# A change to a kernel

A Trainium2 kernel in Tile. Each change is traced through the code before it is run; then its result is given, and at the end why.

## The inputs

From the reference program:

~~~python
D_MODEL = 1024
BATCH = 1
SEQ = 256
DEPTH = 2
GRID_W = 64
CTX_LEN = 256
MIX = D_MODEL
D_A = MIX // 2
D_B = MIX // 2
D_C = MIX // 2
D_D = MIX // 2
CONV_A = 31
CONV_B = 4
CONV_C = 3
PAD_A = (CONV_A // 2, CONV_A // 2)
PAD_B = (2, 1)
PAD_C = (1, 1)
LRU_BLOCK = 128
N_LRU_BLOCKS = D_B // LRU_BLOCK
LRU_C = 8.0
HEAD_DIM = 64
N_HEADS_D = D_D // HEAD_DIM
WIN_H = 8
WIN_W = 16
N_EXPERTS = 16
N_GROUPS = 4
EXPERTS_PER_GROUP = N_EXPERTS // N_GROUPS
TOP_K = 2
D_FF = 512
EPS = 1e-6
N_EVEN = (DEPTH + 1) // 2
N_ODD = DEPTH // 2
kernel_name = 'hybrid_conv_lru_shortconv_natten_moe_dit'
_drawn_inputs = setup_inputs
def setup_inputs(seed: int = 0) -> dict:
    key = jax.random.key(seed)
    ks = jax.random.split(key, 32)
    D = D_MODEL
    def nrm(k, shape, s):
        return jax.random.normal(k, shape, jnp.float32) * s
    a_base = jax.random.uniform(ks[17], (N_EVEN, 2, D_B), jnp.float32, 0.9, 0.999) ** (1.0 / LRU_C)
    b_lambda = jnp.log(a_base) - jnp.log1p(-a_base)
    return {
        'x': nrm(ks[0], (BATCH, SEQ, D), 1.0),
        'c': nrm(ks[1], (BATCH, D), 1.0),
        'ctx': nrm(ks[2], (BATCH, CTX_LEN, D), 1.0),
        'c_ctx': nrm(ks[3], (D,), 1.0),
        'ada_w': nrm(ks[4], (DEPTH, D, 6 * D), 0.5 * D ** -0.5),
        'ada_b': nrm(ks[5], (DEPTH, 6 * D), 0.01),
        'norm_mix_g': 1.0 + nrm(ks[6], (DEPTH, D), 0.05),
        'norm_ffn_g': 1.0 + nrm(ks[7], (DEPTH, D), 0.05),
        'w_out': nrm(ks[8], (DEPTH, MIX, D), MIX ** -0.5),
        'ab_w_in': nrm(ks[9], (N_EVEN, D, 2 * D_A + 2 * D_B), D ** -0.5),
        'a_dw_w': nrm(ks[10], (N_EVEN, CONV_A, D_A), CONV_A ** -0.5),
        'a_dw_b': nrm(ks[11], (N_EVEN, D_A), 0.01),
        'a_ln_g': 1.0 + nrm(ks[12], (N_EVEN, D_A), 0.05),
        'a_ln_b': nrm(ks[13], (N_EVEN, D_A), 0.01),
        'b_conv_w': nrm(ks[14], (N_EVEN, CONV_B, D_B), CONV_B ** -0.5),
        'b_conv_b': nrm(ks[15], (N_EVEN, D_B), 0.01),
        'b_gate_w': nrm(ks[16], (N_EVEN, 2, 2, N_LRU_BLOCKS, LRU_BLOCK, LRU_BLOCK), LRU_BLOCK ** -0.5),
        'b_gate_b': nrm(ks[18], (N_EVEN, 2, 2, D_B), 0.01),
        'b_lambda': b_lambda,
        'cd_w_in': nrm(ks[19], (N_ODD, D, 3 * D_C + 3 * D_D), D ** -0.5),
        'c_conv_w': nrm(ks[20], (N_ODD, CONV_C, D_C), CONV_C ** -0.5),
        'd_rpb': nrm(ks[21], (N_ODD, N_HEADS_D, 2 * WIN_H - 1, 2 * WIN_W - 1), 0.1),
        'router_w': nrm(ks[22], (D, N_EXPERTS), D ** -0.5),
        'router_bias': nrm(ks[23], (N_EXPERTS,), 0.01),
        'moe_w_gate': nrm(ks[24], (DEPTH, N_EXPERTS, D, D_FF), D ** -0.5),
        'moe_w_up': nrm(ks[25], (DEPTH, N_EXPERTS, D, D_FF), D ** -0.5),
        'moe_w_down': nrm(ks[26], (DEPTH, N_EXPERTS, D_FF, D), D_FF ** -0.5),
        'final_g': 1.0 + nrm(ks[27], (D,), 0.05),
    }
def setup_inputs(seed=0):
    import zlib
    import numpy as np
    out = dict(_drawn_inputs(seed))
    spreads = {}
    factors = {'a_dw_b': 8.0, 'a_ln_g': 4.336, 'a_ln_b': 8.0, 'b_gate_b': 24.83, 'd_rpb': 34.16}
    for name, (base, spread) in spreads.items():
        noise = np.random.default_rng([zlib.crc32(name.encode()), seed]).standard_normal(out[name].shape)
        drawn = base * np.exp(spread * noise) if base else spread * noise
        out[name] = __import__('jax').numpy.asarray(drawn.astype(out[name].dtype))
    for name, factor in factors.items():
        out[name] = (out[name] * factor).astype(out[name].dtype)
    return out
~~~

## The kernel

This version passes the check below. Parts that the changes do not touch are left out, as marked.

~~~python
from collections import deque
from contextlib import ExitStack, contextmanager
import concourse.bass as bass
from concourse import mybir
F32 = mybir.dt.float32
F32R = mybir.dt.float32r
BF = mybir.dt.bfloat16
I32 = mybir.dt.int32
AF = mybir.ActivationFunctionType
OP = mybir.AluOpType
AX = mybir.AxisListType
D = 1024
# ... lines 13 to 22 left out
RAWM0, RAWM1 = 1, 0
# ... lines 24 to 30 left out
DIAG = lambda n: n % 2
# ... lines 32 to 40 left out
POOL_TAPS = 0
PE_TAPS = 16
# ... lines 43 to 49 left out
PL_A, PL_B, PL_C = (), (), ()
# ... lines 51 to 57 left out
class Feeder:
    def __init__(self, tc, pool):
# ... lines 60 to 62 left out
        self.extra, self.n, self.ahead, self.only = None, 0, 3, False
        self.gate = self.extra2 = self.hl = None
        self.np, self.part = 0, []
        self.ada, self.na, self.ns, self.pool_lo = None, 0, 0, 0
    def add(self, src, inner, columns=False):
        self.todo.append((src, inner, columns))
# ... lines 69 to 78 left out
    def ada_tile(self):
        self.na += 1
        if not self.ada or self.na % (2 * self.ada[1]) >= self.ada[1]:
            return self.raw_tile(True)
        return self.ada[0].tile([128, 2048], F32, name="rawm", tag="rawm", bufs=self.ada[1])
    def load(self, n=99):
        limit = self.slots() if self.extra else 2
        while self.todo and len(self.loaded) < limit and n:
# ... lines 87 to 89 left out
            if self.gate is not None:
                self.nc.vector.tensor_copy(t[:, 0:1], self.last)
            dst = t.rearrange("p (k f) -> p k f", f=inner)
            if callable(src):
                src = src()
            if type(src) is tuple:
                for i, part in enumerate(src):
                    self.nc.sync.dma_start(dst[:, :, 128 * i:128 * i + 128], part)
            else:
                self.nc.sync.dma_start(dst, src)
            self.loaded.append((t, columns))
# ... lines 101 to 105 left out
    def one(self):
# ... lines 107 to 113 left out
        (t, columns), h = self.part.pop(0)
# ... lines 115 to 120 left out
        with self.tc.high_priority(offset=self.boost):
            nc.scalar.activation(h3, src, AF.Copy, scale=1.0 if self.gate is None else self.gate)
# ... lines 123 to 125 left out
        self.ready.append((hi, lo))
# ... lines 127 to 136 left out
def backbone_kernel(tc, x, c, ctx, c_ctx, ada_w, ada_b, norm_mix_g, norm_ffn_g, w_out,
                    ab_w_in, a_dw_w, a_dw_b, a_ln_g, a_ln_b, b_conv_w, b_conv_b, b_gate_w, b_gate_b, b_lambda,
                    cd_w_in, c_conv_w, d_rpb, router_w, router_bias, moe_w_gate, moe_w_up, moe_w_down, final_g,
# ... lines 140 to 146 left out
def _body(tc, nc, pool, psum, dram, a):
    dbg = a["dbg"] or {}
    V, S, G, T, Q = nc.vector, nc.scalar, nc.gpsimd, nc.tensor, nc.sync
    MARKS.clear()
    def mark(label, ins):
        MARKS.append((label, ins.ins.name))
    def dump(name, ap):
        if name in dbg:
            Q.dma_start(dbg[name], ap.bitcast(F32) if ap.dtype == F32R else ap)
    def dump_h(name):
        if name in dbg:
            Q.dma_start(dbg[name], H)
    def open_pool(name, side=None):
        cm = tc.tile_pool(name=name, bufs=1, reuse_waits="tile", **({"side": side} if side else {}))
        return cm, cm.__enter__()
    def close_pool(cm):
        cm.__exit__(None, None, None)
    XENG = {"V": V, "G": G}
    @contextmanager
    def in_order():
# ... lines 167 to 170 left out
        assert nc.cur_bb is cur
# ... lines 172 to 178 left out
    feed = Feeder(tc, pool)
    turns = [0, True]
    def bank(hold=False):
# ... lines 182 to 184 left out
    def tmp(n=512, dt=F32):
        return pool.tile([128, 512], dt, name="tmp", tag="tmp", bufs=NTMP)[:, :n]
    ident = pool.tile([128, 128], F32, name="ident")
    G.memset(ident, 0.0)
    G.affine_select(out=ident, in_=ident, pattern=[[-1, 128]], base=0, channel_multiplier=1,
                    compare_op=OP.not_equal, fill=1.0)
    CR = tmp()
    Q.dma_start(CR[0:8, :128], a["c"].rearrange("o (k p) -> (o k) p", p=128))
    Q.dma_start(CR[8:16, :128], a["c_ctx"].rearrange("(k p) -> k p", p=128))
    H = pool.tile([128, 4, D], F32, name="H")
    def load_h():
        for r, nm in enumerate(("x", "ctx")):
            Q.dma_start(H[:, 2 * r:2 * r + 2], a[nm][0].rearrange("(t p) d -> p t d", p=128))
# ... lines 198 to 201 left out
    PRa, PRb = tmp(), tmp()
    prow = {}
    def rows_of(dst, items):
        n = 0
        for name, ap in items:
            Q.dma_start(dst[n:n + ap.shape[0], :128], ap)
            prow[name] = n
            n += ap.shape[0]
    def tr(ap, o=1):
        return ap.rearrange("(k p) -> k p", p=128) if o == 1 else ap
    rows_of(PRa, (("gmix", a["norm_mix_g"].rearrange("l (k p) -> (l k) p", p=128)),
# ... lines 213 to 219 stand in the diff
                      ("a_ln_b", a["a_ln_b"].rearrange("o (k p) -> (o k) p", p=128)),
                      ("b_conv_w", a["b_conv_w"].rearrange("o t (k p) -> (o t k) p", p=128)),
                      ("b_conv_b", a["b_conv_b"].rearrange("o (k p) -> (o k) p", p=128)),
                      ("b_gate_b", a["b_gate_b"].rearrange("o d g (k p) -> (o d g k) p", p=128)),
# ... lines 224 to 231 stand in the diff
        Q.dma_start(RB, a["router_bias"].unsqueeze(0).broadcast_to([128, NE]))
    RW = pool.tile([128, 8, NE], F32, name="RW")
    RB = pool.tile([128, NE], F32, name="RB")
    RM_ = pool.tile([128, 2, 8, NE], F32, name="RWm")
    CB = pool.tile([128, 2, NE], F32, name="CB")
    def router_prep(layer):
        A = Am[layer]
        sh2 = pool.tile([128, 8, 2], F32, name="sh2", tag="sh2", bufs=1)
        for t in range(2):
            pt = bank()
            for kk in range(4):
                T.transpose(pt[:, 128 * kk:128 * kk + 128], A[:, t, 128 * kk:128 * kk + 128], ident)
            v = pt.rearrange("p (kk j r) -> p kk j r", kk=4, j=4)
            for j in range(2):
# ... lines 246 to 248 left out
                else:
                    for r in range(2):
                        V.tensor_tensor(RM_[:, r, ks], RW[:, ks], v[:, :, j, r:r + 1].broadcast_to([128, 4, NE]), OP.mult)
# ... lines 252 to 256 left out
        for r in range(2):
            T.matmul(pc[:, NE * r:NE * r + NE], ident[:2, r:r + 1].broadcast_to([2, 128]), cb2[:2], start=True, stop=True)
# ... lines 259 to 263 left out
    gsum = pool.tile([128, 32], F32, name="gsum")
    V.tensor_tensor(gsum, ident[:, 0:32], ident[:, 32:64], OP.add)
    V.tensor_tensor(gsum, gsum, ident[:, 64:96], OP.add)
    V.tensor_tensor(gsum, gsum, ident[:, 96:128], OP.add)
    def ada_unit(layer, t, i):
        s = feed.ada_tile()
        if t:
            src = a["ada_w"][layer, 128 * i:128 * i + 128, 2048 * t:2048 * (t + 1)]
            Q.dma_start(s, src)
        else:
            c0 = 1024 * (i % 2) + 256 * (i // 2)
            src = a["ada_w"][layer, :, c0:c0 + 256].rearrange("(k p) n -> p k n", p=128)
            Q.dma_start(s.rearrange("p (k f) -> p k f", f=256), src)
        return s
    Am = [pool.tile([128, 2, 512], F32, name=f"Am{l}") for l in range(2)]
    def row_params(layer):
        src = a["ada_b"][layer].rearrange("(t j n) -> j t n", t=3, j=4)
        for r in range(2):
            Q.dma_start(Am[layer][r::32], src[:, 1:3])
# ... lines 283 to 287 left out
    T.transpose(pc[:, :16], CR[:16, :128], ident[:16, :16])
# ... lines 289 to 294 left out
    class Ada:
        def __init__(self, layer, t):
            self.layer, self.t, self.k, self.pa, self.q, self.fin = layer, t, 0, None, deque(), None
        def load(self, n=1):
            for _ in range(n):
                k = self.k + len(self.q)
                if k < 8:
                    self.q.append(ada_unit(self.layer, self.t, k))
        def step(self, n=1):
            for _ in range(n):
# ... lines 305 to 314 left out
                else:
                    if self.pa is None:
# ... lines 317 to 319 left out
                if self.k == 8:
                    mark(f"ada{self.layer}{self.t}", r)
                    self.finish()
        def finish(self):
# ... lines 324 to 326 left out
            if t == 2:
                GF = tmp()
                for r in range(2):
                    Q.dma_start(GF[r:64:32], a["norm_ffn_g"][l].rearrange("(j n) -> j n", j=2))
# ... lines 331 to 335 left out
    def rstd(i, sq=None):
        sq = tmp() if sq is None else sq
        for nh in range(2):
            S.activation(sq, Hh(i, nh), AF.Square, accum_out=ss[:, 2 * i + nh:2 * i + nh + 1])
        r = rs[:, i:i + 1]
        G.tensor_tensor(r, ss[:, 2 * i:2 * i + 1], ss[:, 2 * i + 1:2 * i + 2], OP.add)
# ... lines 342 to 348 stand in the diff
    SHs = [pool.tile([128, 8, 2], F32, name=f"SH{l}") for l in range(2)]
    def channel_vectors(layer, s, i):
        pa = bank()
        for k in range(8):
            j = k % 4
            T.matmul(pa[32 * j:32 * j + 32, :256], condT[:, k], s[:, 256 * k:256 * k + 256], start=k < 4, stop=k >= 4)
        A0 = tmp(256)
        (V.tensor_copy if layer == 0 else S.copy)(A0, pa[:, :256])
        return lambda: channel_finish(layer, A0, i)
    def channel_finish(layer, A0, i):
        pt = bank()
        k0 = i - i % 2
        for c in range(2):
            r = T.matmul(pt[:, 2 * c:2 * c + 2], A0[:, 128 * c:128 * c + 128], gsum[:, 0:2], start=True, stop=True)
        bo = prow[f"ada_b{layer}"] + 8 * (i % 2) + k0
        b = PRT[:, bo:bo + 2].unsqueeze(2).broadcast_to([128, 2, 2])
        dst = (SCs if i % 2 else SHs)[layer][:, k0:k0 + 2]
        V.tensor_tensor(dst, pt[:, :4].rearrange("p (c r) -> p c r", c=2), b, OP.add)
        if i % 2:
            go = prow["gmix"] + 8 * layer + k0
            g = PRT[:, go:go + 2].unsqueeze(2).broadcast_to([128, 2, 2])
            V.scalar_tensor_tensor(dst, dst, 1.0, g, OP.add, OP.mult)
# ... lines 371 to 374 left out
    def proj_k(pt, nT, wp, k):
        whi, wlo = (w.rearrange("p (k f) -> p k f", f=128) for w in wp)
        xh, xl = xhl(nT, k)
        for m, (l, r) in enumerate(((whi[:, k], xh), (whi[:, k], xl), (wlo[:, k], xh))):
            ins = T.matmul(pt, l, r, start=k == 0 and m == 0, stop=k == 7 and m == 2)
        return ins
    def proj(nT, wp):
        pt = bank()
        for k in range(8):
            ins = proj_k(pt, nT, wp, k)
        mark("proj", ins)
        return pt
    def norm_T(layer, pl, ada=None, each=None):
        diag = tmp().rearrange("p (i c) -> p i c", i=4)
        for i in range(4):
            rstd(i)
            V.tensor_scalar(diag[:, i], ident, rs[:, i:i + 1], None, OP.mult)
        SC, SH = SCs[layer], SHs[layer]
        nT = [pl.tile([128, 2048], F32R, name="nT", tag="nT", bufs=4) for _ in range(4)]
        for k in range(8):
            if ada and k % 2 == 0:
                ada.step(2)
            pt = bank()
            for i in range(4):
                T.matmul(pt[:, 128 * i:128 * i + 128], Hi(i)[:, 128 * k:128 * k + 128], diag[:, i], start=True, stop=True)
            t = tmp()
            for r in range(2):
# ... lines 402 to 404 left out
                else:
                    S.activation(t[:, hs], pt[:, hs], AF.Identity, scale=SC[:, k, r:r + 1], bias=SH[:, k, r:r + 1])
            hi, lo = xhl(nT, k)
            S.activation(hi, t, AF.Copy)
# ... lines 409 to 415 left out
    def split_to(dst_hi, dst_lo, src, eng=G):
        S.activation(dst_hi, src, AF.Copy)
        eng.tensor_tensor(dst_lo, src, dst_hi.bitcast(F32), OP.subtract)
    pp = bank()
    T.transpose(pp[:, :48], PRa[:48, :128], ident[:48, :48])
    V.tensor_copy(PRT[:, :48], pp[:, :48])
# ... lines 422 to 425 left out
    def vg_unit(g):
        feed.add(tuple(abw[:, :, 512 * b + 128 * g:512 * b + 128 * g + 128] for b in range(2)), 256, True)
    def half_unit(b):
        for h in range(2):
            feed.add(abw[:, :, 512 * b + 256 * h:512 * b + 256 * h + 256], 256, True)
    ada00 = Ada(0, 0)
    vg_unit(3)
    def load_ada(n):
        feed.extra, feed.only = (P0, FIRST), True
        ada00.load(n)
        feed.extra, feed.only = None, False
# ... lines 437 to 446 stand in the diff
        for nh in range(2):
            feed.add(w0[:, 4 * kh:4 * kh + 4, 512 * nh:512 * nh + 512], 512)
    feed.load()
    late_params()
    class Early:
        def __init__(self, n):
            self.n, self.wps, self.pts = n, None, None
        def __call__(self, nT, k):
            if self.wps is None:
                self.wps = [feed.get() for _ in range(self.n)]
                self.pts = [bank() for _ in range(self.n)]
            for wp, pt in zip(self.wps, self.pts):
                proj_k(pt, nT, wp, k)
    early = Early(2)
    nT = norm_T(0, PL, ada00, early)
# ... lines 462 to 473 stand in the diff
    lam = PRT[:, prow["b_lam"]:prow["b_lam"] + 8]
    S.activation(w8[:, 0], lam, AF.Abs)
    S.activation(w8[:, 0], w8[:, 0], AF.Exp, scale=-1.0)
    G.tensor_scalar(w8[:, 1], w8[:, 0], 2.0, None, OP.add)
# ... lines 478 to 494 left out
                pend[0].step()
                if pend[0].k == 8:
                    pend.popleft()
    def seg(ap):
# ... lines 499 to 505 stand in the diff
        pt = vg[1] if vg else proj(nT, feed.get())
        sg = tmp()
        S.activation(sg, pt, AF.Sigmoid)
# ... lines 509 to 541 stand in the diff
        gws[d] = PR_.tile([128, 2, 4, 128], F32, name="gw", tag="gw", bufs=1)
        Q.dma_start(gws[d], a["b_gate_w"][0, d].rearrange("g n k j -> k g n j"))
    ubs = [PR_.tile([128, 2, 260], F32, name="ub")]
# ... lines 545 to 556 stand in the diff
        for t in range(4):
            w = param("b_conv_w", 4 * t + g)
            if t == 0:
                V.tensor_scalar(acc, ub[:, :, 0:256], w, param("b_conv_b", g), OP.mult, OP.add)
            else:
                V.scalar_tensor_tensor(acc, ub[:, :, t:t + 256], w, acc, OP.mult, OP.add)
    rg, iv, th = [None, None], [None, None], [None, None]
    def lru_gates(d):
        rg[d] = PR_.tile([128, 2048], F32, name="rg", tag="rg", bufs=1)
        iv[d] = PR_.tile([128, 2048], F32, name="iv", tag="iv", bufs=1)
        th[d] = PR_.tile([128, 2048], F32, name="th", tag="th", bufs=2)
        for g in range(4):
            s_ = slice(512 * g, 512 * g + 512)
            for q in range(2):
                pt = bank()
                T.matmul(pt, gws[d][:, q, g], vl[:, s_], start=True, stop=True)
                S.activation((rg, iv)[q][d][:, s_], pt, AF.Sigmoid, bias=param("b_gate_b", 8 * d + 4 * q + g))
            S.activation(th[d][:, s_], rg[d][:, s_], AF.Tanh, scale=SP8[:, 4 * d + g:4 * d + g + 1])
            (G if g in PL_A else V).tensor_tensor(iv[d][:, s_], iv[d][:, s_], vl[:, s_], OP.mult)
    def lru_coeff(d):
        for g in range(4):
            s_ = slice(512 * g, 512 * g + 512)
            S.activation(rg[d][:, s_], rg[d][:, s_], AF.Exp, scale=NSP8[:, 4 * d + g:4 * d + g + 1])
            a2 = tmp()
            S.activation(a2, rg[d][:, s_], AF.Square)
            V.scalar_tensor_tensor(th[d][:, s_], a2, 1.0, th[d][:, s_], OP.add, OP.mult)
    def lru_scan(d):
        for g in range(4):
            s_ = slice(512 * g, 512 * g + 512)
            S.activation(th[d][:, s_], th[d][:, s_], AF.Sqrt)
            (G if g in PL_B else V).tensor_tensor(iv[d][:, s_], iv[d][:, s_], th[d][:, s_], OP.mult)
            y = th[d]
            if d == 0:
                lo, hi = 512 * g, 512 * g + 256
                cs, ls = slice(hi, hi + 256), slice(lo, lo + 256)
                V.tensor_tensor_scan(y[:, cs], rg[d][:, cs], iv[d][:, cs], 0.0, OP.mult, OP.add)
# ... lines 593 to 613 stand in the diff
        T.matmul(pb, ident[:, c0:c0 + 1].broadcast_to([128, 128]), A[:, third - 1], start=True, stop=True)
        return pb
    def gates(A, gb, ntile):
        nr = (ntile + 1) // 2
        for r in range(nr):
            for nh in range(2):
                S.activation(gb[:, 1024 * r + 512 * nh:1024 * r + 512 * nh + 512], row_bc(A, 1, 0, r, nh), AF.Copy)
# ... lines 621 to 633 left out
    def add_part(layer, j, part, number=None):
        def src(nm, k0, k1):
            if number is None:
# ... lines 637 to 643 left out
    def out_proj(gb, m_of, ntile, kh, last):
        for nh in range(2):
            pts_ = [bank() for _ in range(ntile)]
            ws = None
            if last and nh:
                feed.ahead = 1
                ws = [feed.get(), feed.get()]
            order = [(k2, i) for k2 in range(2) for i in range(ntile)]
            for k2, i in sorted(order, key=lambda o: o[1]) if ws else order:
                if ws or i == 0:
                    hi, lo = ws[k2] if ws else feed.get()
                if True:
                    for k in range(2):
# ... lines 657 to 660 left out
                        for q, (l, r_) in enumerate(((xh, wh), (xh, wl), (xl, wh))):
                            ins = T.matmul(pts_[i], l, r_, start=m == 0 and q == 0, stop=m == 3 and q == 2)
                    if k2:
                        t = tmp()
                        go = 1024 * (i // 2) + 512 * nh
                        V.tensor_tensor(t, pts_[i], gb[:, go:go + 512], OP.mult)
                        hs = Hh(i, nh)
# ... lines 668 to 687 stand in the diff
    for g in range(4):
        s_ = slice(512 * g, 512 * g + 512)
        (G if g in PL_C else V).tensor_tensor(th[1][:, s_], th[0][:, s_], th[1][:, s_], OP.add)
        ins = (G if g in PL_C else V).tensor_tensor(th[1][:, s_], th[1][:, s_], gg[:, s_], OP.mult)
        split_to(mT[1][:, s_], mT[3][:, s_], th[1][:, s_])
    mark("lru", ins)
    ada_fill(40)
    feed.ada = None
# ... lines 696 to 698 left out
    feed.extra, feed.n = (PX, RAWB0), -1
    feed.pool_lo = 0
# ... lines 701 to 705 left out
    def columns(i, junk, last):
        for k4 in range(2):
            pt = bank()
            for k in range(4):
                T.transpose(pt[:, 128 * k:128 * k + 128], Hi(i)[:, 128 * (4 * k4 + k):128 * (4 * k4 + k) + 128], ident)
# ... lines 711 to 721 left out
    def normed(layer, r, nh):
# ... lines 723 to 725 left out
        if G in [XENG[c] for c in engs]:
            sh = tmp()
            S.activation(sh, psh, AF.Copy)
# ... lines 729 to 731 left out
            XENG[engs[i]].tensor_tensor(x_, x_, sh if engs[i] == "G" else psh, OP.add)
        if nh and layer == 0:
            for i in range(2):
                Q.dma_start(XN[128 * (2 * r + i):128 * (2 * r + i) + 128], xn[:, D * i:D * i + D])
    def out_route(layer, gb, m_of, ntile, junk, prep=None):
        def do(steps):
            for step in steps.split():
# ... lines 739 to 741 left out
                elif step[0] == "C":
# ... lines 743 to 752 left out
        feed.ahead = 3
# ... lines 754 to 758 left out
    if PMADD:
        us_ = tmp()
        PMADD_E = {"G": G, "V": V}
        for n, g in enumerate((2, 1, 0)):
            PMADD_E[PMADD[n]].tensor_tensor(us_, us_ if n else u2[:, 1536:], u2[:, 512 * g:512 * g + 512], OP.add)
        T.matmul(pm, onesm, us_, start=True, stop=True)
    else:
        for g in (3, 2, 1, 0):
            T.matmul(pm, onesm, u2[:, 512 * g:512 * g + 512], start=g == 3, stop=g == 0)
    sqs = []
    for g in range(4):
        s_ = slice(512 * g, 512 * g + 512)
        V.tensor_tensor(u2[:, s_], u2[:, s_], pm, OP.subtract)
        sqs.append(tmp())
        S.activation(sqs[g], u2[:, s_], AF.Square)
# ... lines 774 to 777 left out
            (V if PVADD[g - 1] == "V" else G).tensor_tensor(sqs[0], sqs[0], sqs[g], OP.add)
        sqs = sqs[:1]
    for i in range(4):
        for g, sq in enumerate(sqs):
            T.matmul(pvar[:, i:i + 1], sq[:, 128 * i:128 * i + 128], onesm[:, 0:1], start=g == 0, stop=g == len(sqs) - 1)
    V.tensor_scalar(rs, pvar[:, :4], EPS, None, OP.add)
    G.tensor_tensor(rs, rs, half.broadcast_to([128, 4]), OP.pow)
    sd = tmp()
    for i in range(4):
        V.tensor_scalar(sd[:, 128 * i:128 * i + 128], ident, rs[:, i:i + 1], 512.0, OP.mult, OP.mult)
# ... lines 788 to 791 left out
    for g in range(4):
        s_ = slice(512 * g, 512 * g + 512)
        V.tensor_tensor(u2[:, s_], u2[:, s_], prs, OP.mult)
        ins = S.activation(u2[:, s_], u2[:, s_], AF.Silu, scale=param("a_ln_g", g), bias=param("a_ln_b", g))
        split_to(mT[0][:, s_], mT[2][:, s_], u2[:, s_], V if g % 2 else G)
    mark("conformer", ins)
# ... lines 798 to 802 left out
    x2 = PW.tile([128, 2048], F32, name="xcol", tag="u2", bufs=1)
# ... lines 804 to 812 left out
    feed.extra2, feed.n = (PY, RAWC0), RAWA + RAWB0 - 1
    dump_h("H")
    iota = pool.tile([128, 128], F32, name="iota")
    G.iota(iota, pattern=[[1, 128]], base=0, channel_multiplier=0, allow_small_or_imprecise_dtypes=True)
    tri = pool.tile([128, 128], BF, name="tri")
    G.memset(tri, 1.0)
    G.affine_select(out=tri, in_=tri, pattern=[[1, 128]], base=0, channel_multiplier=-1, compare_op=OP.is_gt, fill=0.0)
# ... lines 820 to 823 left out
    G.affine_select(out=lowm, in_=lowm, pattern=[[1, 4], [-1, 4]], base=0, channel_multiplier=0,
                    compare_op=OP.is_gt, fill=0.0)
# ... lines 826 to 830 left out
    for i in range(4):
        G.memset(RM[:, i, :, 1], 256.0 * (i - 16))
        G.memset(RM[:, i, :, 3], 128.0 * (i - 32))
        G.tensor_copy(RM[:, i, :, 2], pcol[:, 0:1].broadcast_to([128, NE]))
# ... lines 835 to 851 left out
    one = pool.tile([128, 1], F32, name="one")
    odispi = pool.tile([128, 2], I32, name="odispi")
    opos = pool.tile([128, 4], F32, name="opos")
    def ranks(dst, src, ng):
        t1 = tmp()[:, :16 * ng].rearrange("p (g a b) -> p g a b", a=4, b=4)
        t2 = tmp()[:, :16 * ng].rearrange("p (g a b) -> p g a b", a=4, b=4)
        me = src.unsqueeze(3).broadcast_to([128, ng, 4, 4])
        ot = src.unsqueeze(2).broadcast_to([128, ng, 4, 4])
        V.tensor_tensor(t1, ot, me, OP.is_equal)
        V.tensor_tensor(t1, t1, lowm.unsqueeze(1).broadcast_to([128, ng, 4, 4]), OP.mult)
        V.tensor_tensor(t2, ot, me, OP.is_gt)
        V.tensor_tensor(t1, t1, t2, OP.add)
        V.tensor_reduce(dst, t1, AX.X, OP.add)
    def overflow(layer, nt, pl, pos, prepare=None, expert=None, finish=None):
        top = 128 * nt if layer == 0 else 128 * nt + 64
        rv = nc.values_load(cnti[0:1, NE:NE + 1], min_val=0, max_val=top)
        with tc.If(rv > 128):
# ... lines 869 to 873 left out
            else:
# ... lines 875 to 877 left out
                xs, hid, hT = [tmp(), tmp()], tmp(), tmp()
# ... lines 879 to 882 left out
            with tc.For_i(0, NE, 1) as e:
                re = nc.values_load(cnti[0:1, bass.ds(e, 1)], min_val=0, max_val=top)
                we = expert(e) if expert else e
                for q in range(1, nt if layer == 0 else nt + 1):
                    with tc.If(re > 128 * q):
                        V.tensor_scalar(opos[:, :nt], pos[:, :nt, bass.ds(e, 1)].rearrange("p t o -> p (t o)"), -128.0 * q,
                                        None, OP.add)
                        V.tensor_tensor(pm[:, :nt], iota.unsqueeze(1).broadcast_to([128, nt, 128]),
                                        opos[:, :nt].unsqueeze(2).broadcast_to([128, nt, 128]), OP.is_equal)
# ... lines 892 to 901 left out
                        for k in range(8):
                            T.transpose(b_[2 + k // 4][:, 128 * (k % 4):128 * (k % 4) + 128], xg[:, k::8], ident)
                        V.tensor_copy(xs[0], b_[2])
                        V.tensor_copy(xs[1], b_[3])
                        for b, nm in ((0, "moe_w_gate"), (1, "moe_w_up")):
                            wsrc = a[nm][layer][bass.ds(we, 1)].rearrange("o (p k) f -> p (o k) f", p=128)
                            for h in range(4):
                                Q.dma_start(w[h % 2].rearrange("p (k f) -> p k f", f=512), wsrc[:, 2 * h:2 * h + 2])
# ... lines 910 to 914 left out
                        for k in range(4):
                            T.transpose(b_[3][:, 128 * k:128 * k + 128], hid[:, k::4], ident)
                        V.tensor_copy(hT, b_[3])
                        wsrc = a["moe_w_down"][layer][bass.ds(we, 1)].rearrange("o (p k) n -> p (o k) n", p=128)
                        for k in range(4):
                            Q.dma_start(w[k % 2], wsrc[:, k:k + 1].rearrange("p k n -> p (k n)"))
# ... lines 921 to 929 left out
    def route(layer, nt):
# ... lines 931 to 935 left out
        ins = S.activation(score[:, :nt], selt[:, :nt], AF.Sigmoid)
        mark("router", ins)
        dump(f"score{layer}", score)
        se, sc = selt[:, :n_], score[:, :n_]
        V.tensor_tensor(se, sc, RB.unsqueeze(1).broadcast_to([128, n_, NE]), OP.add)
# ... lines 941 to 953 left out
        V.tensor_tensor(mk4, mk4, grk[:, :n_].rearrange("p t g -> p (t g)").unsqueeze(2).broadcast_to([128, 4 * n_, 4]), OP.mult)
# ... lines 955 to 965 left out
    def moe(layer, nt, pl, before_tail=None):
# ... lines 967 to 970 left out
        def slots(e):
            pm_ = pool.tile([128, 4, 128], BF, name="pm", tag="pm", bufs=2)[:, :n_]
            V.tensor_tensor(pm_, iota.unsqueeze(1).broadcast_to([128, n_, 128]),
# ... lines 974 to 1004 left out
        def unit(out_, s, wp, k0, m, last):
            hi, lo = wp
            for k in range(2):
# ... lines 1008 to 1010 left out
                for l, r_ in ((xh, wh), (xh, wl), (xl, wh)):
                    ins = T.matmul(out_, l, r_, start=m == 0, stop=m == last)
# ... lines 1013 to 1120 left out
        for e in (NE - 2, NE - 1):
            dcol = pool.tile([128, 4], F32, name="dcol", tag="dcol", bufs=2)
            V.tensor_scalar(dcol[:, :nt], toff[:, :nt], disp[:, e, 1:2], None, OP.add)
            PT = tmp(dt=F32R)
# ... lines 1125 to 1127 left out
        for i in range(nt):
            for nh in range(2):
# ... lines 1130 to 1137 left out
                ins = (V if nh else G).tensor_tensor(Hh(i, nh), Hh(i, nh), t, OP.add)
# ... lines 1139 to 1156 left out
    def moe_latent(pl, xn):
# ... lines 1158 to 1161 left out
        at = [0] * NE
# ... lines 1163 to 1229 left out
        feed.gate, feed.boost = one, GBOOST
        feed.split()
        feed.gate, feed.boost = None, BOOST
# ... lines 1233 to 1237 left out
        before = tmp()[:, :NE]
# ... lines 1239 to 1287 left out
        def combine(j, PT, y):
            for i in range(2):
                for nh in range(2):
                    for q in range(2):
                        ins = T.matmul(acc[i][nh], PT[:, 128 * i:128 * i + 128], y[:, D * q + 512 * nh:D * q + 512 * nh + 512],
                                       start=j == 0 and q == 0, stop=j == NE - 1 and q == 1)
            return ins
        def passes(st, outs, n):
            per = 3 - len(outs)
            for k in range(n * per):
# ... lines 1298 to 1301 left out
                for m, (l, w_) in enumerate(mm):
                    for o, po in enumerate(outs):
                        c0 = 512 * (k % per + o)
                        ins = T.matmul(po, l, w_[:, c0:c0 + 512], start=k == 0 and m == 0,
                                       stop=k == n * per - 1 and m == len(mm) - 1)
            return ins
        feed.pool_lo, feed.boost, feed.ahead = PL_1, 0, 1
        unit_of = {j: (n, c) for n, unit in enumerate(units) for c, j in enumerate(unit)}
# ... lines 1310 to 1316 left out
        def up(j):
            pu = bank()
            mark(f"u{j}", passes(parts_of(j), [pu], 4))
            return pu
        def evacuate(pu):
            us = tmp()
            S.activation(us, pu, AF.Copy)
# ... lines 1324 to 1327 left out
        def expert(j, us, done):
# ... lines 1329 to 1331 left out
            if more:
                ops.append(operand())
                pts = [collect(units[n + 1], PGs[n + 1], k4) for k4 in range(2)]
            if c == 0:
                for c2, j2 in enumerate(unit):
# ... lines 1337 to 1346 left out
            if small:
                gs = tmp()
                S.activation(gs, pg, AF.Copy)
# ... lines 1350 to 1356 left out
                sl_, hd = tmp(256), tmp(256)
# ... lines 1358 to 1361 left out
            else:
                sl_ = tmp()
# ... lines 1364 to 1368 left out
                for k in range(4):
                    T.transpose(ph[:, 128 * k:128 * k + 128], sl_[:, k::4], ident)
# ... lines 1371 to 1374 left out
            S.activation(hi, src, AF.Copy)
            V.tensor_tensor(lo, src, hi.bitcast(F32), OP.subtract)
            PT = pl.tile([128, 256], F32R, name="PT", tag="PT", bufs=2)
            V.tensor_tensor(PT.rearrange("p (i t) -> p i t", i=2), iota.unsqueeze(1).broadcast_to([128, 2, 128]),
                            dcol[:, j].unsqueeze(2).broadcast_to([128, 2, 128]), OP.is_equal)
# ... lines 1380 to 1382 left out
            if c == len(unit) - 1 and len(PGs) < min(n + 3, len(units)):
                PGs.append(places(units[len(PGs)], posS))
# ... lines 1385 to 1388 left out
            for nh, pb in enumerate(pd):
                h_, l_ = y[:, 512 * nh:512 * nh + 512], y[:, D + 512 * nh:D + 512 * nh + 512]
                S.activation(h_, pb, AF.Copy, scale=wd[:, j, 1:2])
# ... lines 1392 to 1394 left out
        with in_order():
# ... lines 1396 to 1401 left out
            G.dma_start(fg, a["final_g"].unsqueeze(0).broadcast_to([128, D]))
            for nh in range(2):
                S.activation(gb[:, 512 * nh:512 * nh + 512], row_bc(A, 2, 2, 0, nh), AF.Copy)
# ... lines 1405 to 1409 left out
        for i in range(2):
            for nh in range(2):
                t = tmp()
                V.tensor_tensor(t, acc[i][nh], gb[:, 512 * nh:512 * nh + 512], OP.mult)
                ins = (V if nh else G).tensor_tensor(Hh(i, nh), Hh(i, nh), t, OP.add)
        mark("moe", ins)
# ... lines 1416 to 1424 left out
        feed.only = True
        ada10.load(ADA_PRE)
        feed.only = False
# ... lines 1428 to 1441 left out
    feed.extra2 = None
    feed.only = True
# ... lines 1444 to 1451 left out
    feed.extra, feed.only = None, False
# ... lines 1453 to 1455 left out
    cmG, PG = open_pool("bias", "right")
# ... lines 1457 to 1459 left out
    def position_bias():
        RP = dram.tile([NH * 15, 128], F32, name="RP")
        rp0 = tmp()
# ... lines 1463 to 1467 left out
        for h in range(NH):
            for s_ in range(2):
                src = RP[15 * h + 5 - s_:15 * h + 6 - s_, 0:1]
                Q.dma_start(gb_of(h)[64 * s_:64 * s_ + 64],
                            bass.AP(tensor=src.tensor, offset=src.offset, ap=[[1, 64], [128, 6], [1, 64]]))
        G.memset(wm, 0.0)
        for s_ in range(2):
            m_ = wm[64 * s_:64 * s_ + 64, ::-1]
            G.affine_select(out=m_[:, 0:48], in_=m_[:, 0:48], pattern=[[1, 48]], base=8, channel_multiplier=-1,
                            compare_op=OP.is_ge, fill=-1e30)
            G.affine_select(out=m_[:, 16:64], in_=m_[:, 16:64], pattern=[[-1, 48]], base=7 - 16, channel_multiplier=1,
                            compare_op=OP.is_ge, fill=-1e30)
        for h in range(NH):
            G.tensor_tensor(gb_of(h), gb_of(h), wm.unsqueeze(1).broadcast_to([128, 6, 64]), OP.add)
    cmR, PR_ = open_pool("mix1_right", "right")
    position_bias()
    if RAWM1:
        feed.ada = (PR_, RAWM1)
    def proj_lat(wp):
        whi, wlo = (w.rearrange("p (k f) -> p k f", f=128) for w in wp)
        pt = bank()
        for k in range(8):
# ... lines 1490 to 1492 left out
            ins = T.matmul(pt[:, :256], wlo[:, k], x2[:, 0], start=False, stop=k == 7)
        mark("plat", ins)
        return pt
    kT = PR_.tile([128, 2048], F32, name="kT")
# ... lines 1497 to 1499 left out
    qz = PR_.tile([128, 2048], F32, name="qz")
    G.memset(qz, 0.0)
    for g in range(4):
        pt = proj_lat(feed.get())
        t = tmp(256)
        S.activation(t, pt[:, 256:], AF.Copy, scale=0.125)
# ... lines 1506 to 1509 left out
    vv = PR_.tile([128, 2048], F32, name="vv")
    pvs = [bank() for _ in range(4)]
    for k2 in range(4):
        hi, lo = feed.get()
        for k in range(2):
            nh_, nl_ = xhl(nT, 2 * k2 + k)
            wh, wl = hi[:, 512 * k:512 * k + 512], lo[:, 512 * k:512 * k + 512]
            for i in range(4):
                xh, xl = nh_[:, 128 * i:128 * i + 128], nl_[:, 128 * i:128 * i + 128]
                for q, (l, r_) in enumerate(((xh, wh), (xh, wl), (xl, wh))):
# ... lines 1520 to 1528 left out
    def attend(h, i):
# ... lines 1530 to 1536 left out
        p_ = PR_.tile([128, 512], F32, name="pp", tag="pp", bufs=3)
        S.activation(p_, ps, AF.Exp, bias=mx[:, 0:1], accum_out=mx[:, 1:2])
# ... lines 1539 to 1541 left out
    def turn(h, i):
        if i == 0:
            pTs[h] = PR_.tile([128, 1024], F32, name="pT", tag="pT", bufs=2).rearrange("p (t q) -> p t q", t=4)
        pt = bank()
        for kt in range(4):
            T.transpose(pt[:, 128 * kt:128 * kt + 128], probs[h, i][:, 128 * kt:128 * kt + 128], ident)
        S.copy(pTs[h][:, :, 128 * i:128 * i + 128], pt.rearrange("p (t q) -> p t q", t=4))
    def outputs(g):
# ... lines 1550 to 1555 left out
        t = tmp(256)
        ins = V.tensor_copy(t, po[:, :256])
        split_to(*mhl(4 + g), t)
        return ins
    cpads = PR_.tile([128, 4, 260], F32, name="cpads")
    cpad = [cpads[:, g] for g in range(4)]
    G.memset(cpads, 0.0)
    def conv_tile(part, g):
        pt = proj_lat(feed.get())
        t = tmp(256)
        S.copy(t, pt[:, 256:])
        if part == 0:
            V.tensor_tensor(cpad[g][:, 1:257], pt[:, :256], t, OP.add)
            return
        V.tensor_tensor(t, pt[:, :256], t, OP.add)
        if part == 1:
            V.tensor_tensor(cpad[g][:, 1:257], cpad[g][:, 1:257], t, OP.mult)
# ... lines 1573 to 1579 stand in the diff
                V.scalar_tensor_tensor(acc, cpad[g][:, q:q + 256], w, acc, OP.mult, OP.add)
        V.tensor_tensor(acc, acc, t, OP.mult)
        split_to(*mhl(g), acc)
    conv_tiles = deque((part, g) for part in range(3) for g in range(4))
    steps = [(h, i) for h in range(NH) for i in range(2)]
    for n in range(len(steps) + LAG):
# ... lines 1586 to 1590 left out
        if n >= LAG:
            h, i = steps[n - LAG]
            turn(h, i)
            if h % 2 and i:
                ins = outputs(h // 2)
    mark("attn", ins)
# ... lines 1597 to 1601 left out
    feed.ada = None
# ... lines 1603 to 1614 left out
    feed.extra, feed.n = (PX, RAWB1), -1
    feed.hl, feed.np = (PX, HLX_1) if HLX_1 else None, -1
# ... lines 1617 to 1631 left out
    for i in range(2):
# ... lines 1633 to 1635 left out
        Q.dma_start(a["out"][0, 128 * i:128 * i + 128], ot)
# ... lines 1637 to 1639 left out
_INS = ['x', 'c', 'ctx', 'c_ctx', 'ada_w', 'ada_b', 'norm_mix_g', 'norm_ffn_g', 'w_out', 'ab_w_in', 'a_dw_w', 'a_dw_b',
        'a_ln_g', 'a_ln_b', 'b_conv_w', 'b_conv_b', 'b_gate_w', 'b_gate_b', 'b_lambda', 'cd_w_in', 'c_conv_w', 'd_rpb',
        'router_w', 'router_bias', 'moe_w_gate', 'moe_w_up', 'moe_w_down', 'final_g']
_OUTS = [((1, 256, 1024), 'float32')]
def kernel(**inputs):
# ... lines 1645 to 1651 left out
    for name in _INS:
        v = _np.ascontiguousarray(inputs[name])
        arrays[f"in_{name}_dram"] = v
        args.append(nc.dram_tensor(f"in_{name}_dram", v.shape, _mybir.dt.from_np(v.dtype), kind="ExternalInput").ap())
    for i, (shape, dtype) in enumerate(_OUTS):
        dt = _mybir.dt.from_np(_np.dtype(dtype))
        args.append(nc.dram_tensor(f"out_{i}_dram", shape, dt, kind="ExternalOutput").ap())
# ... lines 1659 to 1662 left out
~~~

## The check

Each version is built for the chip and then run in the instruction-level simulator with its race detector on. The run must end, and the outputs must be finite and agree with the reference within bounds. A version can fail by a data race, a semaphore race, a deadlock, NaN or inf, wrong values, a read of memory that it has not written, or a refusal by the build. The simulator fills memory that was never written with NaN and refuses most reads of bytes that still belong to an earlier tile. Tile gives a tile its slot at its first write; tiles of one tag take their slots in the order in which the code first writes them, while other ready work may be reordered; a deadlock over slots is found when the kernel is built. The race detector takes semaphore waits and drains, with what follows from them, as order. Queue order serves between TensorE's matmuls and transposes, except in the row-tile case below; on another engine it does not order a compute instruction's write after an earlier compute instruction's read, whatever the distance. It also counts as data races, when nothing orders them, two engines on one PSUM bank and 32-partition quadrant, reads included; two matmuls from different row tiles of one tiling mode into one bank and quadrant; and two Pool instructions in which different Q7 cores both read or both write the same 16 partitions, the cores being counted from each operand's start partition. A wait on an engine's compute instruction covers its earlier compute instructions. Most reads of SBUF or PSUM bytes last written under another tensor's name are refused, padding included.

## Change 1, to the kernel above

~~~diff
--- before.py
+++ after.py
@@ -213,7 +213,7 @@
                   ("ada_b0", a["ada_b"][0, 0:2048].rearrange("(k p) -> k p", p=128)),
                   ("ada_b1", a["ada_b"][1, 0:2048].rearrange("(k p) -> k p", p=128))))
     load_h()
-    V.memset(PRb[:, :128], 0.0)
+    V.memset(PRb, 0.0)
     def late_params():
         rows_of(PRb, (("a_dw_b", a["a_dw_b"].rearrange("o (k p) -> (o k) p", p=128)),
                       ("a_ln_g", a["a_ln_g"].rearrange("o (k p) -> (o k) p", p=128)),
@@ -224,8 +224,10 @@
                       ("b_lam", a["b_lambda"].rearrange("o d (k p) -> (o d k) p", p=128))))
         for nm in ("a_dw_b", "a_ln_g", "a_ln_b", "b_conv_w", "b_conv_b", "b_gate_b", "b_lam"):
             prow[nm] += 48
-        Q.dma_start(PRb[:124, 128:256], a["a_dw_w"].rearrange("o t (k p) -> (o t k) p", p=128))
-        Q.dma_start(PRb[:12, 256:384], a["c_conv_w"].rearrange("o t (k p) -> (o t k) p", p=128))
+        for b in range(3):
+            src = a["a_dw_w"][0, 12 * b:min(12 * b + 12, 31)].rearrange("t (G c) -> G t c", c=32)
+            Q.dma_start(PRb[32 * b:32 * b + 16, 128:128 + 32 * src.shape[1]].rearrange("G (t c) -> G t c", c=32), src)
+        Q.dma_start(PRb[64:76, 384:512], a["c_conv_w"].rearrange("o t (k p) -> (o t k) p", p=128))
         for l in range(2):
             row_params(l)
         Q.dma_start(RW, a["router_w"].rearrange("(k p) e -> p k e", p=128))
@@ -342,7 +344,7 @@
         G.tensor_scalar(r, r, 1.0 / D, EPS, OP.mult, OP.add)
         G.tensor_tensor(r, r, half, OP.pow)
     PRT = pool.tile([128, 128], F32, name="PRT")
-    DWT = pool.tile([128, 136], F32, name="DWT")
+    DWT = pool.tile([128, 140], F32, name="DWT")
     def param(name, i=0):
         return PRT[:, prow[name] + i:prow[name] + i + 1]
     SCs = [pool.tile([128, 8, 2], F32, name=f"SC{l}") for l in range(2)]
@@ -437,10 +439,9 @@
     load_ada(PRE_ADA)
     feed.load()
     load_ada(8 - PRE_ADA)
-    for g in (2, 1):
+    half_unit(2)
+    for g in (2, 1, 0):
         vg_unit(g)
-    half_unit(2)
-    vg_unit(0)
     half_unit(3)
     w0 = a["w_out"][0].rearrange("(k p) n -> p k n", p=128)
     for kh in (1, 0):
@@ -462,12 +463,14 @@
     close_pool(cm0)
     pp = bank()
     T.transpose(pp[:, :80], PRb[:80, :128], ident[:80, :80])
-    T.transpose(pp[:, 128:252], PRb[:124, 128:256], ident[:124, :124])
-    T.transpose(pp[:, 252:264], PRb[:12, 256:384], ident[:12, :12])
+    for q in range(8):
+        b, c0 = q // 3, 128 + 128 * (q % 3)
+        T.transpose(pp[:, 128 + 16 * q:144 + 16 * q], PRb[32 * b:32 * b + 16, c0:c0 + 128],
+                    ident[32 * b:32 * b + 16, 32 * b:32 * b + 16])
+    T.transpose(pp[:, 256:268], PRb[64:76, 384:512], ident[64:76, 64:76])
     V.tensor_copy(PRT[:, 48:128], pp[:, :80])
-    V.tensor_copy(DWT, pp[:, 128:264])
+    V.tensor_copy(DWT, pp[:, 128:268])
     cmR, PR_ = open_pool("mix0_right", "right")
-    feed.ada = (PR_, RAWM0)
     SP8 = pool.tile([128, 8], F32, name="SP8")
     NSP8 = pool.tile([128, 8], F32, name="NSP8")
     w8 = pool.tile([128, 4, 8], F32, name="w8")
@@ -499,7 +502,7 @@
         return ap.rearrange("p (s t) -> p s t", s=2)
     ups = PW.tile([128, 2304], F32, name="ups", tag="ups", bufs=1)
     G.memset(ups, 0.0)
-    ups_ = [ups[:, 576 * g:576 * g + 572].rearrange("p (s t) -> p s t", s=2) for g in range(4)]
+    ups_ = [ups[:, 576 * g:576 * g + 576].rearrange("p (s t) -> p s t", s=2) for g in range(4)]
     def value_gate(g, vg=None):
         v = vg[0] if vg else proj(nT, feed.get())
         ada_fill(ADA_V)
@@ -509,33 +512,25 @@
         V.tensor_tensor(ups_[g][:, :, 15:271], seg(v), seg(sg), OP.mult)
         ada_fill(ADA_G)
     u2 = PW.tile([128, 2048], F32, name="u2", tag="u2", bufs=1)
-    def taps(g, eng, ts):
-        dst = seg(u2[:, 512 * g:512 * g + 512])
-        for t in ts:
-            w = DWT[:, 4 * t + g:4 * t + g + 1]
-            src = ups_[g][:, :, t:t + 256]
-            if t == 0:
-                ins = eng.tensor_scalar(dst, src, w, param("a_dw_b", g), OP.mult, OP.add)
-            elif eng is G:
-                m_ = seg(PR_.tile([128, 512], F32, name="cm", tag="cm", bufs=1))
-                G.tensor_tensor(m_, src, w.unsqueeze(2).broadcast_to([128, 2, 256]), OP.mult)
-                ins = G.tensor_tensor(dst, dst, m_, OP.add)
-            else:
-                ins = V.scalar_tensor_tensor(dst, src, w, dst, OP.mult, OP.add)
-        if len(ts):
-            mark(f"conv{g}", ins)
-    def taps_pe(g, ts):
+    zs = {}
+    def pack(g):
+        z = zs[g] = PR_.tile([128, 4, 2, 288], F32, name="cz", tag="cz", bufs=1)
+        for G4 in range(4):
+            for j in range(4):
+                G.dma_start(z[32 * j:32 * j + 32, G4, :, :284], ups_[g][32 * G4:32 * G4 + 32, :, j:j + 284])
+    def conv(g):
+        ws = []
+        for h in range(2):
+            ws.append(tmp().rearrange("p (q G c) -> p q G c", q=8, c=32))
+            G.tensor_tensor(ws[-1], gsum.unsqueeze(1).unsqueeze(1).broadcast_to([128, 8, 2, 32]),
+                            DWT[:, :128].rearrange("p (q G) -> p q G", q=8)[:, :, 4 * g + 2 * h:4 * g + 2 * h + 2]
+                            .unsqueeze(3).broadcast_to([128, 8, 2, 32]), OP.mult)
         pt = bank()
-        diag = PR_.tile([128, 2048], F32, name="diag", tag="iv", bufs=1)
-        for n, t in enumerate(ts):
-            d_ = diag[:, 128 * n:128 * n + 128]
-            w = DWT[:, 4 * t + g:4 * t + g + 1]
-            if DIAG(n):
-                S.activation(d_, ident, AF.Copy, scale=w)
-            else:
-                G.tensor_tensor(d_, ident, w.broadcast_to([128, 128]), OP.mult)
-            T.matmul(seg(pt), d_, ups_[g][:, :, t:t + 256], start=n == 0, stop=n == len(ts) - 1)
-        return pt
+        for q in range(8):
+            for G4 in range(4):
+                T.matmul(seg(pt[32 * G4:32 * G4 + 32]), ws[G4 // 2][:, q, G4 % 2], zs[g][:, G4, :, 4 * q:4 * q + 256],
+                         start=q == 0, stop=q == 7)
+        S.activation(u2[:, 512 * g:512 * g + 512], pt, AF.Identity, bias=param("a_dw_b", g))
     vl = PR_.tile([128, 2048], F32, name="vl", tag="vl", bufs=1)
     gws = [None, None]
     def load_gates(d):
@@ -545,12 +540,13 @@
     for ub in ubs:
         G.memset(ub, 0.0)
     value_gate(3, early.pts)
-    for g in (2, 1):
-        value_gate(g)
+    pack(3)
     for g in range(4):
         pt = proj(nT, feed.get())
         if g == 0:
             load_gates(0)
+        if g == 2:
+            conv(3)
         ub = ubs[0]
         S.activation(ub[:, :, 2:258], seg(pt), AF.Copy)
         acc = seg(vl[:, 512 * g:512 * g + 512])
@@ -593,21 +589,29 @@
                 V.tensor_tensor_scan(y[:, ls], rg[d][:, ls], iv[d][:, ls], y[:, hi + 255:hi + 256], OP.mult, OP.add)
             else:
                 V.tensor_tensor_scan(y[:, s_][:, ::-1], rg[d][:, s_][:, ::-1], iv[d][:, s_][:, ::-1], 0.0, OP.mult, OP.add)
-    def lru(d):
-        if d:
-            load_gates(1)
-        lru_gates(d)
-        lru_coeff(d)
-        lru_scan(d)
     feed.pool_lo = PL_S
-    lru(0)
+    lru_gates(0)
+    value_gate(2)
+    pack(2)
+    lru_coeff(0)
+    value_gate(1)
+    conv(2)
+    pack(1)
+    lru_scan(0)
+    load_gates(1)
+    lru_gates(1)
     value_gate(0)
-    lru(1)
+    conv(1)
+    pack(0)
+    lru_coeff(1)
+    lru_scan(1)
     gg = PR_.tile([128, 2048], F32, name="gg", tag="vl", bufs=1)
     for g in range(4):
         pt = proj(nT, feed.get())
         S.activation(gg[:, 512 * g:512 * g + 512], pt, AF.Gelu_apprx_tanh)
         ada_fill(ADA_E)
+        if g == 1:
+            conv(0)
     def row_bc(A, third, j0, r, nh):
         pb = bank()
         c0 = 32 * (j0 + nh) + r
@@ -668,20 +672,12 @@
                         (G if HADD(last, nh, i, ntile) else V).tensor_tensor(hs, hs, t, OP.add)
                     yield
         mark(f"wout{kh}", ins)
-    taps(3, G, range(31))
-    taps(0, G, range(POOL_TAPS))
-    for g in (2, 1):
-        taps(g, V, range(31))
     close_pool(cmL)
     cmL, PL = open_pool("mix0_m")
     cmM, PM = open_pool("mix0_m1")
     mT = [(PM if i % 2 else PL).tile([128, 2048], F32R, name=f"mT{i}") for i in range(4)]
     if ADA_E1:
         ada_fill(ADA_E1)
-    pt = taps_pe(0, range(31 - PE_TAPS, 31))
-    taps(0, V, range(POOL_TAPS, 31 - PE_TAPS))
-    dst = seg(u2[:, :512])
-    V.tensor_tensor(dst, dst, seg(pt), OP.add)
     gb = PW.tile([128, 2304], F32, name="gb", tag="ups", bufs=1)
     gates(Am[0], gb, 4)
     m_of = lambda k: (mT[k // 4][:, 512 * (k % 4):512 * (k % 4) + 512], mT[2 + k // 4][:, 512 * (k % 4):512 * (k % 4) + 512])
@@ -1573,7 +1569,7 @@
             return
         acc = tmp(256)
         for q in range(3):
-            w = DWT[:, 124 + 4 * q + g:125 + 4 * q + g]
+            w = DWT[:, 128 + 4 * q + g:129 + 4 * q + g]
             if q == 0:
                 V.tensor_scalar(acc, cpad[g][:, 0:256], w, None, OP.mult)
             else:
~~~

### Trace

1. Hunks in order.
- H1: the memset covers all 512 columns of `PRb`.
- H2: `a_dw_w` goes into `PRb` in three DMAs at partitions 0:16, 32:48, 64:80, columns from 128; `c_conv_w` goes to `PRb[64:76, 384:512]`.
- H3: `DWT` grows from 136 to 140 columns.
- H4: weight feed order becomes vg3, half 2, vg 2, 1, 0, half 3.
- H5: eight transposes plus one into one PSUM bank `pp`, from start partitions 0, 32, 64; `feed.ada = (PR_, RAWM0)` is removed.
- H6: `ups_` segments are 288 wide instead of 286.
- H7: `taps` and `taps_pe` give way to `pack` (16 Pool DMAs into tag `cz`, bufs=1) and `conv` (two `tmp` tiles, one bank, 32 matmuls, one activation into `u2`).
- H8, H9: new call order of `value_gate`, `pack`, `conv`, `lru_*`.
- H10: late taps removed.
- H11: `c_conv_w` offset in `DWT` moves from 124 to 128.

2. H1, H2: is every byte the transposes read written? b=0: taps 0:12, 12·32 = 384 columns, 128:512. b=1: taps 12:24, the same columns on partitions 32:48. b=2: taps 24:31, 7·32 = 224 columns, 128:352 on partitions 64:80. q=7 has b=2, c0=256 and reads 256:384, so 352:384 (tap 31, which does not exist) is read; `V.memset(PRb, 0.0)` makes it zero. `c_conv_w` sits at 384:512, clear of 352. `rows_of` writes only `:128`. G has 512/32 = 16 entries, matching 16 partitions.

3. H5 values. Block q covers 128 columns = 4 taps × 32 channels; taps 12b + 4(q%3) + j = 4q + j. After the transpose, partition 32j+c, column 16q+G holds w[4q+j, 32G+c]. Columns 128..256 of `pp` take q=0..7, 256:268 take `c_conv_w`; the copy of 128:268 is 140 columns, equal to the new `DWT`. H11 reads 128+4q+g, at most 139. The indices agree.

4. H5 bank use: do the transposes conflict in `pp`? One line gives the bank: `pp = bank()`. The contraction rows of each transpose are the input's partitions.
- First: `PRb[:80, :128]`, K=80, start 0, output partitions 0:128.
- q=0,1,2: `PRb[0:16, ...]`, `ident[0:16, 0:16]`, K=16, row start 0, outputs `pp[:, 128:176]`.
- q=3,4,5: `PRb[32:48, ...]`, `ident[32:48, 32:48]`, K=16, row start 32, outputs `pp[:, 176:224]`.
- q=6,7: `PRb[64:80, ...]`, K=16, row start 64, outputs `pp[:, 224:256]`.
- Last: `PRb[64:76, 384:512]`, K=12, row start 64, output `pp[:, 256:268]`.
The Trainium skill, "TensorE: Matmul & The Clock Gate", states that the tile's row position follows the partition where the operands start in SBUF, and that small-K matmuls sliced at partitions 32i land in distinct row groups and run concurrently. So q=2 (row tile 0), q=3 (row tile 32) and q=6 (row tile 64) are different row tiles of equal size, K=16 by 128 columns. Each output spans all 128 partitions, so all four quadrants of the one bank are shared.

5. Does anything order q=2 against q=3? They are neighbours on TensorE and write disjoint columns (160:176 and 176:192). No semaphore wait on q=2 is written, and q=3's inputs come from a DMA and `ident`, neither of which depends on q=2. Tile gives two TensorE instructions in one bank queue order only, and the check states that queue order does not serve across row tiles. The Trainium skill, "PSUM — Partial Sum Buffer", states that different row tiles may not use one bank at the same time, that software must keep them apart, and that a different address in the same bank and quadrant still collides. In the earlier version all three transposes started at partition 0, one row position. The pairs q=2/q=3 and q=5/q=6 are the conflict the check counts as a data race, whatever the schedule.

6. H4 against consumption. `early` takes two `feed.get()` for vg3. Then four projections (half 2), `value_gate(2)`, `value_gate(1)`, `value_gate(0)`, four projections (half 3). The feed order vg3, half 2, vg2, vg1, vg0, half 3 matches. Removing `feed.ada` sends `ada_tile` to `raw_tile(True)`, whose lines are left out.

7. H6, `pack`. `value_gate` writes columns 15:271 of a 288 segment; `G.memset(ups, 0.0)` covers all 4·576 = 2304. Source columns j..j+284 reach at most 287 ≤ 288. Destination `z[32j:32j+32, G4, :, :284]`; the 16 DMAs write disjoint regions. The matmul reads 4q..4q+256, at most 284, so columns 284:288 of `z` stay unread. SBUF to SBUF, equal dtype, partitions from dim 0: legal for the Pool queue.

8. `conv` values. `gsum[p, c]` is 1 where p%32 = c. `ws[h][p, q, G, c]` = gsum × DWT[p, 16q+4g+2h+G], 8·2·32 = 512 columns, one `tmp`. For group G4, lhsT row 32j+c', column c is w[4q+j, ·] when c' = c; rhs row 32j+c' holds ups[t+4q+j]. The sum over q and j is taps 0..31 with tap 31 zero, at the same pad of 15. The bias `a_dw_b` comes in the activation. Both Pool inputs start at partition 0.

9. `conv` PSUM. K=128, so all matmuls share one row position; outputs are column tiles at 0, 32, 64, 96, each 2·256 = 512 columns. `start=q == 0` clears bits only in the quadrant written, so the four groups do not disturb each other, and column tiles may share a bank on disjoint partitions.

10. Slots of `cz` (bufs=1). Order: pack3, conv3, pack2, conv2, pack1, conv1, pack0, conv0. Each later `pack` follows the `conv` that releases the slot, and each `conv` needs its pack, `DWT`, two `tmp` and a bank. No cycle shows. `gb` reuses tag `ups` after pack0 has read it, a release Tile tracks. All four `u2` groups are written before the mean matmuls.

11. Space. `cz` adds 4·2·288·4 = 9216 bytes per partition to `mix0_right`. Removed: `rawm` 8192 and `cm` 2048 bytes, 10240 in all. That pool shrinks by 1024 bytes. `diag` shared tag `iv` and frees nothing. `z` is last read in `conv(0)`, before the place where `taps_pe` used the same pool.

12. Weighing. Values, feed order, slots and space close on the printed lines. A build refusal is possible from the new operand forms (transposes at partitions 32 and 64, the four-dimensional broadcasts), but no printed rule is broken: the start partitions are multiples of 32 and both operands of each transpose start alike. The one fault found is in steps 4 and 5: transposes from row tiles 0, 32 and 64 write the single bank `pp` on all quadrants with queue order alone. It stands early in the kernel and does not depend on scheduling. The forecast is a reported data race on that PSUM bank, first at q=2 against q=3.

Verdict before the run: it fails with a data race (chance of passing: 10 in 100).

### Result

The version failed with a data race.

~~~text
PsumBankConflict: PSUM bank conflict (core 0): PE WRITE(psb_469) and the earlier PE WRITE(psb_469) both use PSUM bank 0, partitions 0-31, and nothing orders them: the earlier instruction is PE instruction #169 and engine PE is only synchronized with PE instructions through #147. PSUM collision: two Tensor Engine matmuls from different row tiles (stationary operands at SBUF partitions 0 and 32, tiling mode 32x128) write the same PSUM bank quadrant (partitions 0-127 and 0-127) without ordering. The PE array runs different row tiles of one tiling mode concurrently; on trn2 this is NRT error 1004 (PSUM_COLLISION) at 4 or more fp32 columns per matmul and silently wrong sums at 1-2 columns.
Prior Instruction I-473 :  PE Matmult out=[dt.float32@psb_469_set+160:[[512, 128], [1, 16]]] in=[dt.float32@ident_63_set:[[128, 16], [1, 16]], dt.float32@tmp_73_set+384:[[512, 16], [1, 128]]] start_tensor_calc=True stop_tensor_calc=True is_transpose=True tile_size=(32, 128) tile_position=(0, 0) 
Current Instruction I-474 :  PE Matmult wait:S[DMAHW2_49]>=64 out=[dt.float32@psb_469_set+176:[[512, 128], [1, 16]]] in=[dt.float32@ident_63_set+4128:[[128, 16], [1, 16]], dt.float32@tmp_73_set+16512:[[512, 16], [1, 128]]] start_tensor_calc=True stop_tensor_calc=True is_transpose=True tile_size=(32, 128) tile_position=(32, 0) 
~~~

## Trying a fix

Steps 4 and 5 found it: I-473 at `psb_469_set+160` is q=2 from row tile 0, I-474 at `+176` is q=3 from row tile 32, both in bank 0. The q=5/q=6 pair needs the same cure, a wait between row groups.

~~~diff
--- before.py
+++ after.py
@@ -464,11 +464,14 @@
     pp = bank()
     T.transpose(pp[:, :80], PRb[:80, :128], ident[:80, :80])
-    for q in range(8):
-        b, c0 = q // 3, 128 + 128 * (q % 3)
-        T.transpose(pp[:, 128 + 16 * q:144 + 16 * q], PRb[32 * b:32 * b + 16, c0:c0 + 128],
-                    ident[32 * b:32 * b + 16, 32 * b:32 * b + 16])
-    T.transpose(pp[:, 256:268], PRb[64:76, 384:512], ident[64:76, 64:76])
     V.tensor_copy(PRT[:, 48:128], pp[:, :80])
-    V.tensor_copy(DWT, pp[:, 128:268])
+    for b in range(3):
+        for q in range(3 * b, min(3 * b + 3, 8)):
+            c0, o = 128 + 128 * (q % 3), 128 + 16 * (q % 3)
+            T.transpose(pp[:, o:o + 16], PRb[32 * b:32 * b + 16, c0:c0 + 128],
+                        ident[32 * b:32 * b + 16, 32 * b:32 * b + 16])
+        if b == 2:
+            T.transpose(pp[:, 160:172], PRb[64:76, 384:512], ident[64:76, 64:76])
+        nb = 48 if b < 2 else 44
+        V.tensor_copy(DWT[:, 48 * b:48 * b + nb], pp[:, 128:128 + nb])
     cmR, PR_ = open_pool("mix0_right", "right")
     SP8 = pool.tile([128, 8], F32, name="SP8")
~~~

Each row group now reuses columns from 128 that the previous `V.tensor_copy` read. The next group's first transpose must wait for that copy, which waited for the earlier transposes, so both pairs are ordered. No bank or slot is added, and the copies fill 48 + 48 + 44 = 140 columns of `DWT`. The slot plan was already built; the remaining risk is a fault the race hid in the Pool DMAs of `pack`, the column-tiled `conv`, or the values. Chance of passing: 82 in 100.

The patched version passed the check.

The run confirms that the waits around the copies order q=2/q=3 and q=5/q=6, and no second fault showed; the patched version was not run on a chip. The patch cures the fault: the waits keep the row groups apart in the bank. "Each row group now reuses columns from 128" that a copy read holds for b=1 and b=2 only: before b=0 only `pp[:, :80]` was read. `pack` and `conv` stay whole.

## Why change 1 failed

Different row tiles of one tiling mode may not write one bank and quadrant without ordering, disjoint columns included; the message and the Trainium skill, "PSUM — Partial Sum Buffer", both give this rule. The earlier kernel's three transposes all started at partition 0, so queue order was enough. A chip would be harmed: both sources give error 1004 from 4 fp32 columns, and these transposes write 16 (not run on a chip).

The trace in hindsight. Steps 4 and 5 decided it: they took the row tile from each operand's start partition and named the pair that the message reports. The message does not name q=5/q=6, which crosses row tiles in the same way. Step 4 is wrong in one detail: K=16 is the size of the data, while the message gives row tiles of 32x128. The first result settles step 12's doubt about a build refusal: the transposes at partitions 32 and 64 and the broadcasts were built. The patched version keeps them, and `pack` and `conv` unchanged, which supports steps 6 to 11 in the simulator only. Step 6 rested on the left-out `raw_tile` and on `feed.get`, step 4 on the left-out body of `bank`.

To carry over. When a change adds transposes or matmuls whose inputs have few rows and start at different partitions among 0, 32, 64 and 96, list each one's row tile and output bank. Two row tiles of one tiling mode that write one bank and quadrant need separate banks or quadrants, a wait or an explicit drain between them (a read by another engine that the next write must wait for will do), or a rewrite from one start partition, even when their columns are disjoint.
